# A change to a kernel

A Trainium2 kernel in raw Bass. Each change is traced through the code before it is run; then its result is given, and at the end why.

## The inputs

From the reference program:

~~~python
D_MODEL = 1024
BATCH = 1
SEQ = 256
DEPTH = 2
N_A_LAYERS = DEPTH // 2
N_B_LAYERS = DEPTH - N_A_LAYERS
N_DENSE_LAYERS = (DEPTH + 1) // 2
N_MOE_LAYERS = DEPTH // 2
SB_HEADS = 16
SB_HEAD_DIM = D_MODEL // SB_HEADS
MLA_HEADS = 16
Q_LORA_RANK = 384
KV_LORA_RANK = 256
QK_NOPE_DIM = 64
QK_ROPE_DIM = 32
V_HEAD_DIM = 64
ROPE_THETA = 10000.0
D_FF_DENSE = 2816
N_EXPERTS = 8
TOP_K = 2
D_FF_EXPERT = 3584
Q_BLOCK = 128
EXPERT_BLOCK = 128
EPS = 1e-6
kernel_name = "yoco_stickbreak_mla_moe_trunk"
_drawn_inputs = setup_inputs
def setup_inputs(seed: int = 0) -> dict:
    key = jax.random.key(seed)
    ks = iter(jax.random.split(key, 32))
    def w(shape, fan_in):
        return jax.random.normal(next(ks), shape, jnp.float32) * (fan_in ** -0.5)
    def g(shape):
        return 1.0 + 0.02 * jax.random.normal(next(ks), shape, jnp.float32)
    sb_w = SB_HEADS * SB_HEAD_DIM
    return {
        "x": jax.random.normal(next(ks), (BATCH, SEQ, D_MODEL), jnp.float32),
        "g_mix": g((DEPTH, D_MODEL)),
        "g_ffn": g((DEPTH, D_MODEL)),
        "sb_w_qkv": w((N_A_LAYERS, D_MODEL, 3 * sb_w), D_MODEL),
        "sb_w_o": w((N_A_LAYERS, sb_w, D_MODEL), sb_w),
        "kv_g_src": g((D_MODEL,)),
        "kv_w_a": w((D_MODEL, KV_LORA_RANK + QK_ROPE_DIM), D_MODEL),
        "kv_g_a": g((KV_LORA_RANK,)),
        "kv_w_b": w((KV_LORA_RANK, MLA_HEADS * (QK_NOPE_DIM + V_HEAD_DIM)), KV_LORA_RANK),
        "kv_g_k_nope": g((QK_NOPE_DIM,)),
        "kv_g_k_pe": g((QK_ROPE_DIM,)),
        "mla_w_q_a": w((N_B_LAYERS, D_MODEL, Q_LORA_RANK), D_MODEL),
        "mla_g_q_a": g((N_B_LAYERS, Q_LORA_RANK)),
        "mla_w_q_b": w((N_B_LAYERS, Q_LORA_RANK, MLA_HEADS * (QK_NOPE_DIM + QK_ROPE_DIM)), Q_LORA_RANK),
        "mla_g_q_nope": g((N_B_LAYERS, QK_NOPE_DIM)),
        "mla_g_q_pe": g((N_B_LAYERS, QK_ROPE_DIM)),
        "mla_w_o": w((N_B_LAYERS, MLA_HEADS * V_HEAD_DIM, D_MODEL), MLA_HEADS * V_HEAD_DIM),
        "ffn_w_gate": w((N_DENSE_LAYERS, D_MODEL, D_FF_DENSE), D_MODEL),
        "ffn_w_up": w((N_DENSE_LAYERS, D_MODEL, D_FF_DENSE), D_MODEL),
        "ffn_w_down": w((N_DENSE_LAYERS, D_FF_DENSE, D_MODEL), D_FF_DENSE),
        "moe_w_router": w((N_MOE_LAYERS, D_MODEL, N_EXPERTS), D_MODEL),
        "moe_b_router": 0.01 * jax.random.normal(next(ks), (N_MOE_LAYERS, N_EXPERTS), jnp.float32),
        "moe_w_gate": w((N_MOE_LAYERS, N_EXPERTS, D_MODEL, D_FF_EXPERT), D_MODEL),
        "moe_w_up": w((N_MOE_LAYERS, N_EXPERTS, D_MODEL, D_FF_EXPERT), D_MODEL),
        "moe_w_down": w((N_MOE_LAYERS, N_EXPERTS, D_FF_EXPERT, D_MODEL), D_FF_EXPERT),
    }
def setup_inputs(seed=0):
    import zlib
    import numpy as np
    out = dict(_drawn_inputs(seed))
    spreads = {}
    factors = {'kv_g_src': 8.0,
     'kv_g_a': 6.13,
     'kv_g_k_nope': 8.0,
     'kv_g_k_pe': 8.0,
     'mla_g_q_a': 6.618,
     'mla_g_q_nope': 8.0,
     'mla_g_q_pe': 8.0,
     'moe_b_router': 101.207}
    for name, (base, spread) in spreads.items():
        noise = np.random.default_rng([zlib.crc32(name.encode()), seed]).standard_normal(out[name].shape)
        drawn = base * np.exp(spread * noise) if base else spread * noise
        out[name] = __import__('jax').numpy.asarray(drawn.astype(out[name].dtype))
    for name, factor in factors.items():
        out[name] = (out[name] * factor).astype(out[name].dtype)
    return out
~~~

## The kernel

This version passes the check below. Parts that the changes do not touch are left out, as marked.

~~~python
from contextlib import ExitStack
import concourse.bass as bass
from concourse import mybir
ALL = slice(None)
F32 = mybir.dt.float32
F32R = mybir.dt.float32r
I32 = mybir.dt.int32
U32 = mybir.dt.uint32
ALU = mybir.AluOpType
ACT = mybir.ActivationFunctionType
AXX = mybir.AxisListType.X
P = 128
D = 1024
S = 256
T = S // P
KD = D // P
HEADS = 16
HD = 64
ROPE = 32
QK = HD + ROPE
RQ = 384
RKV = 256
FD = 2816
FT = FD // P
FE = 3584
NE = 8
CH = 512
NC = FE // CH
EPS = 1e-6
# ... lines 30 to 35 stand in the diff
G_MIX0, G_FFN0, G_KV, G_MIX1, G_FFN1, G_KVA, G_QA, G_KN, G_QN = 0, 8, 16, 24, 32, 40, 42, 45, 46
NG = 47
# ... lines 38 to 75 left out
def build(nc, x_d, gains_d, gpe_d, rope_d, gffn1_d, wr_d, br_d, w, eg, eu, ed, out_d):
    pre = plan(w)
    NPRE = len(pre)
    first = {}
# ... lines 80 to 82 left out
    NI = len(item_units)
    assert NI % RAW == 0 and NI % HI == 0 and NI % LO == 0
    with ExitStack() as ctx:
# ... lines 86 to 98 left out
        def sem(name):
            return ctx.enter_context(nc.semaphore(name))
# ... lines 101 to 104 left out
        xs = put("xs", [P, T, D])
        xTh = put("xTh", [P, KD, S], F32R)
        xTl = put("xTl", [P, KD, S], F32R)
        ident = put("ident", [P, P])
        ones = put("ones", [P, P])
        before = put("before", [P, P])
# ... lines 111 to 120 left out
        eps = put("eps", [P, 1])
        one = put("one", [P, 1])
        ss = put("ss", [P, 4])
        rt = put("rt", [P, 4])
# ... lines 125 to 144 left out
        kva, qa = put("kva", [P, T, RKV + ROPE], off=o), put("qa", [P, T, RQ], off=o + 2304)
# ... lines 146 to 153 left out
        (gbc, iota, onehot, ST, xgh, xgl, sl, hb, hTh, hTl, ysb, lg, mv, mi, ix, is1, is2, msk, gte, pex, ged,
         posm, cnt, rank, sel, slot, gt, ef, junk, tab) = lay(
            ("gbc", [P, D], F32), ("iota", [P, P], F32), ("onehot", [P, T, P], F32), ("ST", [P, S], F32),
            ("xgh", [P, KD, P], F32R), ("xgl", [P, KD, P], F32R), ("sl", [P, 2, CH], F32), ("hb", [P, 2, CH], F32),
            ("hTh", [P, 2, CH], F32R), ("hTl", [P, 2, CH], F32R), ("ysb", [P, D], F32),
# ... lines 159 to 172 stand in the diff
        spm_ready, expo_ready, att_exp, att_ready = sem("spm_ready"), sem("expo_ready"), sem("att_exp"), sem("att_ready")
        oT_raw, oTh_ready, oT_ready = sem("oT_raw"), sem("oTh_ready"), sem("oT_ready")
        x_added = sem("x_added")
        silu_ready, h_ready, fTh_ready, fT_ready = (sem("silu_ready"), sem("h_ready"),
                                                              sem("fTh_ready"), sem("fT_ready"))
        low_out, low_scaled, lowT_raw, lowTh_ready, lowT_ready = (
            sem("low_out"), sem("low_scaled"), sem("lowT_raw"), sem("lowTh_ready"), sem("lowT_ready"))
        kvb_out, qb_out = sem("kvb_out"), sem("qb_out")
        kq_normed, kqT_raw, qT_out, kT_out = sem("kq_normed"), sem("kqT_raw"), sem("qT_out"), sem("kT_out")
        sc_ready, max_ready, p_exp, p_ready = sem("sc_ready"), sem("max_ready"), sem("p_exp"), sem("p_ready")
        pT_raw, pT_ready, mask_ready = sem("pT_raw"), sem("pT_ready"), sem("mask_ready")
# ... lines 184 to 195 stand in the diff
                n *= s
            return n
# ... lines 198 to 203 left out
        class Units:
            def __init__(self, one_unit):
                self.n, self.one_unit = 0, one_unit
            def until(self, n):
                while self.n < min(n, NPRE):
                    self.one_unit(self.n, self.n, unit_floats(self.n))
                    self.n += 1
# ... lines 211 to 216 stand in the diff
                dst = shape_unit(raw[u % RAW], size(dims), *dims)
                if isinstance(src, list):
                    for m, part in enumerate(src):
                        sp.dma_start(dst[:, :, m, :], part).then_inc(raw_landed[u % RAW], 16)
                else:
                    sp.dma_start(dst, src).then_inc(raw_landed[u % RAW], 16)
            def load_item(j, e):
                for i, (kind, c, q) in enumerate(item_units):
                    s = (NPRE + i) % RAW
                    sp.wait_ge(lo_ready, j * NI + (NPRE + i - RAW + 1))
# ... lines 227 to 238 left out
            sp.wait_ge(route_ready, 1)
            over = sp.value_load(tab[0:1, 1:2], min_val=0, max_val=OVER)
            with sp.If(over > 0):
# ... lines 242 to 248 stand in the diff
        def landed(eng, u, j=None):
            s = u % RAW
            tails = sum(pre[v][0] == "tail" for v in range(s, min(u + 1, NPRE), RAW))
            uses = 16 * (u // RAW + 1 + tails)
# ... lines 253 to 259 stand in the diff
            def round_unit(u, n, floats, j=None):
                landed(act, n, j)
                if j is None and u >= HI:
                    act.wait_ge(units_used, u - HI + 1)
                elif j is not None:
                    act.wait_ge(units_used, j * NI + (n - HI + 1))
                act.activation(hi[n % HI][:, 0:floats], raw[n % RAW][:, 0:floats], ACT.Copy).then_inc(hi_ready, 1)
            units = Units(round_unit)
# ... lines 268 to 273 stand in the diff
                    if n:
                        act.wait_ge(units_used, norm_after[n])
                    for k in (2 * b, 2 * b + 1):
                        got = act.activation(xTh[:, k, :], ps[:, 4 + b, (k % 2) * S:(k % 2 + 1) * S], ACT.Copy,
                                             scale=gains[:, g + k:g + k + 1])
# ... lines 279 to 286 stand in the diff
                act.wait_ge(units_used, first["qkv"] + 2 * c + 2)
                b = 4 * (c % 2)
                if c < 4:
                    dst = (qT if c < 2 else kT)[:, 4 * (c % 2):4 * (c % 2) + 4, :]
                    act.activation(dst, ps[:, b:b + 4, 0:S], ACT.Copy, scale=HD ** -0.5 if c < 2 else 1.0).then_inc(qkv_out, 1)
                else:
                    act.activation(v1[:, :, (c - 4) * CH:(c - 3) * CH], ps[:, b:b + T, :], ACT.Copy).then_inc(qkv_out, 1)
            def log_part(h):
# ... lines 295 to 297 left out
                act.activation(ln_[:, h % 4, :], ab[:, h % 4, :], ACT.Exp, scale=-1.0).then_inc(act_done, 1)
                act.wait_ge(act_done, 2 * h + 2)
                act.activation(ln_[:, h % 4, :], ln_[:, h % 4, :], ACT.Ln, bias=one[:]).then_inc(lnp_ready, 1)
# ... lines 301 to 303 left out
            def head_out(layer, p):
                act.wait_ge(oT_raw, 8 * layer + p + 1)
                act.activation(xTh[:, p, :], ps[:, 4 + p % 2, 0:S], ACT.Copy).then_inc(oTh_ready, 1)
            for i in range(HEADS + 4):
                if i < HEADS:
                    log_part(i)
                if 2 <= i < HEADS + 2:
                    att_part(i - 2)
# ... lines 312 to 318 stand in the diff
                nt = 4 if c < 5 else 2
                last = first["gate"] + 4 * c + (3 if c < 5 else 1)
                units.until(last + 4)
                act.wait_ge(units_used, last + 1)
                if c:
                    act.wait_ge(h_ready, c)
                b = 4 * (c % 2)
# ... lines 326 to 338 stand in the diff
                                     scale=gains[:, G_KVA + k:G_KVA + k + 1])
            got.then_inc(lowTh_ready, 1)
            for q in range(2):
                units.until(first["kvb"] + q + 4)
                act.wait_ge(units_used, first["kvb"] + q + 1)
                for n in range(2):
                    for t in range(T):
# ... lines 346 to 349 left out
                        act.activation(kf[:, t, hs, 0:HD], src[:, :, 0:HD], ACT.Copy).then_inc(kvb_out, 1)
            norm_transposed(3, G_MIX1)
# ... lines 352 to 358 stand in the diff
                                     scale=gains[:, G_QA + k:G_QA + k + 1])
            got.then_inc(lowTh_ready, 1)
            for q in range(3):
                units.until(first["qb"] + q + 4)
                act.wait_ge(units_used, first["qb"] + q + 1)
# ... lines 364 to 372 stand in the diff
                act.activation(qT2[0:QK, 2 * g:2 * g + 2, :], ps[0:QK, (2 * g) % 8, :].rearrange("p (h s) -> p h s", h=2),
                               ACT.Copy, scale=gains[0:QK, G_QN:G_QN + 1]).then_inc(qT_out, 1)
            scale = float(QK) ** -0.5
            def p_part(h):
                act.wait_ge(max_ready, h + 1)
                act.activation(pm[:, h % 4, 0:P], pm[:, h % 4, 0:P], ACT.Exp, scale=scale, bias=nm[:, h, 0:1],
                               accum_out=sm[:, h, 0:1]).then_inc(p_exp, 1)
                act.activation(pm[:, h % 4, P:384], pm[:, h % 4, P:384], ACT.Exp, scale=scale, bias=nm[:, h, 1:2],
                               accum_out=sm[:, h, 1:2]).then_inc(p_exp, 1)
            def pt_part(h):
                act.wait_ge(pT_raw, h + 1)
                act.activation(pt[:, h % 4, :], ps[:, 6 + h % 2, 0:384], ACT.Copy).then_inc(pT_ready, 1)
            for i in range(HEADS + 4):
                if i < HEADS:
                    p_part(i)
                if 2 <= i < HEADS + 2:
                    pt_part(i - 2)
# ... lines 390 to 427 stand in the diff
            def after(ins):
                steps[0] += 1
                ins.then_inc(dve_done, 1)
                dve.wait_ge(dve_done, steps[0])
            def subtract_unit(u, n, floats, j=None):
                dve.wait_ge(hi_ready, n + 1 if j is None else j * NI + (n + 1))
                dve.tensor_tensor(lo[n % LO][:, 0:floats], raw[n % RAW][:, 0:floats],
                                  hi[n % HI][:, 0:floats].bitcast(F32), ALU.subtract).then_inc(lo_ready, 1)
            units = Units(subtract_unit)
            def reciprocal_root(k, cols):
# ... lines 438 to 447 stand in the diff
            def norm_transposed(n, g):
                for b in range(4):
                    dve.wait_ge(xTh_ready, 4 * n + b + 1)
                    for k in (2 * b, 2 * b + 1):
                        got = dve.scalar_tensor_tensor(
                            out=xTl[:, k, :], in0=ps[:, 4 + b, (k % 2) * S:(k % 2 + 1) * S], scalar=gains[:, g + k:g + k + 1],
                            in1=xTh[:, k, :].bitcast(F32), op0=ALU.mult, op1=ALU.subtract)
# ... lines 455 to 465 stand in the diff
            dve.tensor_tensor(wrl[:], wr[:], wrh[:].bitcast(F32), ALU.subtract).then_inc(wr_ready, 1)
            normalise(1)
# ... lines 468 to 471 left out
            def softplus_part(h):
                dve.wait_ge(lnp_ready, h + 1)
                dve.scalar_tensor_tensor(out=spb[:, h % 4, :], in0=ps[:, h % 4, 0:384], scalar=0.0, in1=ln_[:, h % 4, :],
                                         op0=ALU.max, op1=ALU.add).then_inc(sp_ready, 1)
            def head_out(layer, p):
                dve.wait_ge(oTh_ready, 8 * layer + p + 1)
                dve.tensor_tensor(xTl[:, p, :], ps[:, 4 + p % 2, 0:S], xTh[:, p, :].bitcast(F32),
                                  ALU.subtract).then_inc(oT_ready, 1)
# ... lines 480 to 489 left out
            for c in range(6):
# ... lines 491 to 496 left out
                b = 4 * (c % 2)
                dve.tensor_tensor(hm[:, 0:nt, :], sg[:, 0:nt, :], ps[:, b:b + nt, S:2 * S], ALU.mult).then_inc(h_ready, 1)
                dve.wait_ge(fTh_ready, c + 1)
                dve.tensor_tensor(fTl[:, 4 * c:4 * c + nt, :], hm[:, 0:nt, :], fTh[:, 4 * c:4 * c + nt, :].bitcast(F32),
                                  ALU.subtract).then_inc(fT_ready, 1)
            units.until(first["down"] + 11 + 3)
            add_projection(1, "down", 11)
            normalise(3)
            norm_transposed(2, G_KV)
            units.until(first["kva"] + 1 + 4)
            dve.wait_ge(low_out, 1)
            for t in range(T):
                after(dve.tensor_tensor_reduce(ra[:].rearrange("p h r -> p (h r)")[:, 0:RKV], kva[:, t, 0:RKV], kva[:, t, 0:RKV],
# ... lines 510 to 512 left out
            dve.engine_nop().then_inc(sumsq_ready, 1)
            reciprocal_root(4, 4)
            for t in range(T):
                dve.tensor_scalar(kva[:, t, 0:RKV], kva[:, t, 0:RKV], rs[:, t:t + 1], None, ALU.mult).then_inc(low_scaled, 1)
                after(dve.scalar_tensor_tensor(out=ra[:, t, :], in0=kva[:, t, RKV:RKV + ROPE], scalar=rs[:, 2 + t:3 + t],
                                               in1=gpe[:, 0, :], op0=ALU.mult, op1=ALU.mult))
            def rotate(dst, src, other, t, heads):
                cos = rope[:, t, 0, :].unsqueeze(1).to_broadcast([P, heads, ROPE])
                sin = rope[:, t, 1, :].unsqueeze(1).to_broadcast([P, heads, ROPE])
                half = ROPE // 2
# ... lines 523 to 550 left out
            dve.engine_nop().then_inc(sumsq_ready, 1)
            reciprocal_root(5, T)
            for t in range(T):
                dve.tensor_scalar(qa[:, t, :], qa[:, t, :], rs[:, t:t + 1], None, ALU.mult).then_inc(low_scaled, 1)
# ... lines 555 to 557 left out
            dve.engine_nop().then_inc(sumsq_ready, 1)
# ... lines 559 to 566 left out
            dve.wait_ge(rms_ready, 6)
# ... lines 568 to 576 left out
            dve.engine_nop().then_inc(sumsq_ready, 1)
            dve.wait_ge(rms_ready, 7)
# ... lines 579 to 586 left out
            for g in range(8):
                dve.wait_ge(kqT_raw, 2 * g + 2)
                dve.tensor_scalar(kT2[0:QK, 2 * g:2 * g + 2, :],
                                  ps[0:QK, (2 * g + 1) % 8, :].rearrange("p (h s) -> p h s", h=2),
                                  gains[0:QK, G_KN:G_KN + 1], None, ALU.mult).then_inc(kT_out, 1)
            dve.wait_ge(mask_ready, 1)
            def max_part(h):
# ... lines 594 to 597 left out
                dve.tensor_scalar(nm[:, h, :], mx[:, h, :], -float(QK) ** -0.5, None, ALU.mult).then_inc(max_ready, 1)
            def share_part(h):
                dve.wait_ge(p_exp, 2 * h + 2)
                after(dve.reciprocal(rc[:, h, :], sm[:, h, :]))
                dve.tensor_scalar(pm[:, h % 4, 0:P], pm[:, h % 4, 0:P], rc[:, h, 0:1], None, ALU.mult).then_inc(p_ready, 1)
                dve.tensor_scalar(pm[:, h % 4, P:384], pm[:, h % 4, P:384], rc[:, h, 1:2], None,
                                  ALU.mult).then_inc(p_ready, 1)
# ... lines 605 to 615 left out
            dve.wait_ge(xT_raw, 20)
# ... lines 617 to 626 left out
            dve.tensor_tensor(ged[:, :, 0], mv[:, :, 1], mv[:, :, 0], ALU.subtract).then_inc(gap_ready, 1)
# ... lines 628 to 631 left out
            dve.tensor_tensor(msk[:], is1[:], is2[:], ALU.add).then_inc(msk_ready, 1)
# ... lines 633 to 647 left out
            for e in range(NE):
                after(dve.tensor_tensor(rank[:, e + 1:e + 2], rank[:, e:e + 1], cnt[:, e:e + 1], ALU.add))
            for r in range(OVER):
# ... lines 651 to 663 stand in the diff
            after(dve.tensor_scalar(ef[:, 0:1], rank[:, NE:NE + 1], float(NE), None, ALU.add))
# ... lines 665 to 706 stand in the diff
                pool.memset(tile[:], value).then_inc(ones_set, 1)
            pool.wait_ge(ones_set, 7)
# ... lines 709 to 713 left out
            pool.affine_select(out=ntri[:], in_=ntri[:], compare_op=ALU.is_ge, fill=0.0, base=0,
                               pattern=[[-1, P]], channel_multiplier=1).then_inc(consts_ready, 1)
# ... lines 716 to 727 left out
            pool.memset(mask[:], 0.0).then_inc(pool_done, 1)
            pool.wait_ge(pool_done, 1)
# ... lines 730 to 736 stand in the diff
        def _(pe):
            def three(out, a, b, start, stop):
                pe.matmul(out, a[0], b[0], start=start, stop=False, skip_group_check=True)
                pe.matmul(out, a[0], b[1], start=False, stop=False, skip_group_check=True)
                return pe.matmul(out, a[1], b[0], start=False, stop=stop, skip_group_check=True)
# ... lines 742 to 754 stand in the diff
            def projection(name, a_h, a_l, tiles, wait_rows):
                for q in range(tiles // 2):
                    wh, wl = split(first[name] + q)
                    for kk in range(2):
                        k = 2 * q + kk
                        wait_rows(k)
                        for t in range(T):
                            for half in range(2):
                                got = three(ps[:, 2 * t + half, :], both(a_h, a_l, ALL, k, slice(t * P, t * P + P)),
                                            both(wh, wl, ALL, kk, slice(half * CH, half * CH + CH)), k == 0, k == tiles - 1)
# ... lines 765 to 777 stand in the diff
                            if c < 4:
                                got = three(ps[:, b + m, 0:S], both(wh, wl, ALL, kk, slice(m * P, m * P + P)),
# ... lines 780 to 783 left out
                    got.then_inc(units_used, 1)
# ... lines 785 to 798 left out
            def v_part(layer, h, values, probs, ready):
                p, r = h // 2, slice(HD * (h % 2), HD * (h % 2) + HD)
                pe.wait_ge(ready, h + 1)
# ... lines 802 to 808 left out
            for i in range(HEADS + 3):
# ... lines 810 to 812 left out
                    sum_part(i - 2)
                if i >= 3:
# ... lines 815 to 821 stand in the diff
                    pe.wait_ge(h_ready, c - 1)
                u0 = first["gate"] + 4 * c
                if c < 5:
# ... lines 825 to 830 stand in the diff
                                    got = three(ps[:, b + m, n * S:(n + 1) * S], both(wh, wl, ALL, kk, slice(m * P, m * P + P)),
                                                both(xTh, xTl, ALL, k, slice(0, S)), k == 0 and n == 0, k == 7)
                            got.then_inc(units_used, 1)
                else:
                    for q in range(2):
                        wh, wl = split(u0 + q)
                        for m in range(2):
                            for kk in range(4):
                                for n in range(2):
                                    k = 4 * q + kk
                                    got = three(ps[:, b + m, n * S:(n + 1) * S], both(wh, wl, ALL, kk, n, slice(m * P, m * P + P)),
                                                both(xTh, xTl, ALL, k, slice(0, S)), k == 0 and n == 0, k == 7)
                        got.then_inc(units_used, 1)
# ... lines 844 to 853 stand in the diff
                            got = three(ps[:, bank + t, 0:cols], both(a_h, a_l, ALL, k, slice(t * P, t * P + P)),
                                        both(wh, wl, ALL, kk, slice(0, cols)), k == 0, k == 7)
                    got.then_inc(units_used, 1)
            def low_transposed(src, tiles, scaled):
                pe.wait_ge(low_scaled, scaled)
                for k in range(tiles):
                    for t in range(T):
# ... lines 861 to 867 stand in the diff
                wh, wl = split(first["kvb"] + q)
                for n in range(2):
                    for t in range(T):
                        for k in range(2):
                            got = three(ps[:, (4 if q == 0 else 0) + 2 * n + t, :], both(cTh, cTl, ALL, k, slice(t * P, t * P + P)),
                                        both(wh, wl, ALL, k, slice(n * CH, n * CH + CH)), k == 0, k == 1)
# ... lines 874 to 882 stand in the diff
                wh, wl = split(first["qb"] + q)
# ... lines 884 to 889 left out
                got.then_inc(units_used, 1)
# ... lines 891 to 922 left out
            projection("mlo", xTh, xTl, KD, lambda k: pe.wait_ge(oT_ready, 8 + k + 1))
            transpose_x(4)
            pe.wait_ge(xT_ready, 20)
# ... lines 926 to 935 left out
            pe.matmul(ps[:, 1, 2 * NE:3 * NE], ones[:], msk[:, 0, :], start=True, stop=False)
# ... lines 937 to 955 stand in the diff
                    done[0] += 1
                    pe.wait_ge(lo_ready, j * NI + (n + 1))
                    return halves(n, kind)
                def hidden(c, n):
                    for q in range(2):
# ... lines 961 to 964 left out
                        got.then_inc(units_used, 1)
                def turn(c):
                    pe.wait_ge(eh_ready, j * NC + (c + 2))
                    pe.wait_ge(ehT_ready, j * NC + (c + 1))
                    for q in range(2):
                        for k in range(2):
                            i = 2 * q + k
# ... lines 972 to 979 stand in the diff
                        for k in range(2):
# ... lines 981 to 985 left out
                        got.then_inc(units_used, 1)
                for c in range(NC):
                    pe.wait_ge(eh_ready, j * NC + max(c, 1))
# ... lines 989 to 1006 stand in the diff
    ang = np.arange(S, dtype=np.float32)[:, None] * freq[None, :]
# ... lines 1008 to 1037 left out
~~~

## The check

Each version is built for the chip and then run in the instruction-level simulator with its race detector on. The run must end, and the outputs must be finite and agree with the reference within bounds. A version can fail by a data race, a semaphore race, a deadlock, NaN or inf, wrong values, a read of memory that it has not written, or a refusal by the build. The simulator fills memory that was never written with NaN and refuses most reads of bytes that still belong to an earlier tile.

## Change 1, to the kernel above

~~~diff
--- before.py
+++ after.py
@@ -30,6 +30,7 @@
 FAR = 4096.0
 OVER = S * 2 // (P + 1)
 ITEMS = NE + OVER
+FILLS = 7
 NEG = -1e30
 UNIT = 2048
 RAW, HI, LO = 7, 3, 3
@@ -159,14 +160,15 @@
             ("lg", [P, T, NE], F32), ("mv", [P, T, 8], F32), ("mi", [P, T, 8], U32), ("ix", [P, T, 8], F32),
             ("is1", [P, T, NE], F32), ("is2", [P, T, NE], F32), ("msk", [P, T, NE], F32), ("gte", [P, T, NE], F32),
             ("pex", [P, T], F32), ("ged", [P, T, 4], F32), ("posm", [P, T, NE], F32), ("cnt", [P, NE], F32),
-            ("rank", [P, NE + 1], F32), ("sel", [P, OVER, NE], F32), ("slot", [P, T, ITEMS], F32),
-            ("gt", [P, T, ITEMS], F32), ("ef", [P, 8], F32), ("junk", [P, NE], F32), ("tab", [P, 8], I32))
+            ("rank", [P, NE + 1], F32), ("sel", [P, OVER, NE], F32), ("slot", [P, T, ITEMS + 1], F32),
+            ("gt", [P, T, ITEMS + 1], F32), ("ef", [P, 8], F32), ("junk", [P, NE], F32), ("tab", [P, 8], I32))
         ps = ctx.enter_context(nc.psum_tensor("ps", [P, 8, CH], F32))
         raw_landed = [sem(f"raw_landed{i}") for i in range(RAW)]
         hi_ready, lo_ready, units_used = sem("hi_ready"), sem("lo_ready"), sem("units_used")
-        consts_in, x_in, ones_set, consts_ready = sem("consts_in"), sem("x_in"), sem("ones_set"), sem("consts_ready")
+        consts_in, ones_set, consts_ready = sem("consts_in"), sem("ones_set"), sem("consts_ready")
+        x_in = [sem(f"x_in{t}") for t in range(T)]
         dve_done, act_done, pool_done = sem("dve_done"), sem("act_done"), sem("pool_done")
-        sumsq_ready, rms_ready, xs_ready = sem("sumsq_ready"), sem("rms_ready"), sem("xs_ready")
+        sumsq_ready, squares_ready, rms_ready, xs_ready = sem("sumsq_ready"), sem("squares_ready"), sem("rms_ready"), sem("xs_ready")
         xT_raw, xTh_ready, xT_ready = sem("xT_raw"), sem("xTh_ready"), sem("xT_ready")
         qkv_out = sem("qkv_out")
         z_ready, lnp_ready, sp_ready = sem("z_ready"), sem("lnp_ready"), sem("sp_ready")
@@ -184,12 +186,10 @@
         logits_ready, wr_ready, gap_ready, gexp_ready = sem("logits_ready"), sem("wr_ready"), sem("gap_ready"), sem("gexp_ready")
         msk_ready, pos_ready, route_ready, gbc_in, iota_ready = (
             sem("msk_ready"), sem("pos_ready"), sem("route_ready"), sem("gbc_in"), sem("iota_ready"))
-        onehot_ready, gath_ready, xgh_ready, xg_ready, ST_raw, ST_ready = (
-            sem("onehot_ready"), sem("gath_ready"), sem("xgh_ready"), sem("xg_ready"), sem("ST_raw"), sem("ST_ready"))
+        onehot_ready, xgh_ready, aux_filled, aux_read = sem("onehot_ready"), sem("xgh_ready"), sem("aux_filled"), sem("aux_read")
         esilu_ready, eh_ready, ehT_raw, ehTh_ready, ehT_ready = (
             sem("esilu_ready"), sem("eh_ready"), sem("ehT_raw"), sem("ehTh_ready"), sem("ehT_ready"))
-        ysb_ready, back_ready, back_added, out_done = (
-            sem("ysb_ready"), sem("back_ready"), sem("back_added"), sem("out_done"))
+        ysb_ready, out_done = sem("ysb_ready"), sem("out_done")
         def size(dims):
             n = 1
             for s in dims:
@@ -211,6 +211,8 @@
         block = ctx.enter_context(nc.Block())
         @block.sync
         def _(sp):
+            for t in range(T):
+                sp.dma_start(x[:, t, :], x_d[t * P:(t + 1) * P, :]).then_inc(x_in[t], 16)
             for u, (_, dims, src) in enumerate(pre):
                 if u >= RAW:
                     sp.wait_ge(lo_ready, u - RAW + 1)
@@ -242,7 +244,7 @@
                 with sp.Fori(0, over) as r:
                     e = sp.value_load(tab[0:1, bass.ds(r + 2, 1)], min_val=0, max_val=NE - 1)
                     load_item(r + NE, e)
-            sp.wait_ge(back_added, over * 4 + (4 * NE + 1))
+            sp.wait_ge(aux_read, over * FILLS + (NE * FILLS + 6))
             for t in range(T):
                 sp.dma_start(out_d[t * P:(t + 1) * P, :], x[:, t, :]).then_inc(out_done, 16)
             sp.wait_ge(out_done, 16 * T)
@@ -253,7 +255,6 @@
             eng.wait_ge(raw_landed[s], uses if j is None else j * (16 * NI // RAW) + uses)
         @block.scalar
         def _(act):
-            act.dma_start(x[:], x_d.rearrange("(t p) d -> p t d", p=P)).then_inc(x_in, 16)
             for dst, src in ((gains[:], gains_d), (gpe[:], gpe_d), (rope[:], rope_d.rearrange("(t p) a r -> p t a r", p=P)),
                              (wr[:], wr_d.rearrange("(k p) e -> p k e", p=P)), (br[:], br_d.partition_broadcast(P))):
                 act.dma_start(dst, src).then_inc(consts_in, 16)
@@ -268,6 +269,17 @@
             def root(k, cols):
                 act.wait_ge(sumsq_ready, k)
                 act.activation(rt[:, 0:cols], ss[:, 0:cols], ACT.Sqrt, bias=eps[:]).then_inc(rms_ready, 1)
+            def mean_squares(n, k):
+                for t in range(T):
+                    if n:
+                        act.wait_ge(x_added, T * (n - 1) + t + 1)
+                        act.wait_ge(xT_raw, 4 * (n if n < 3 else n))
+                    else:
+                        act.wait_ge(x_in[t], 16)
+                    act.activation(xs[:, t, :], x[:, t, :], ACT.Square, scale=D ** -0.5,
+                                   accum_out=ss[:, t:t + 1]).then_inc(squares_ready, 1)
+                act.wait_ge(squares_ready, T * (n + 1))
+                act.activation(rt[:, 0:T], ss[:, 0:T], ACT.Sqrt, bias=eps[:]).then_inc(rms_ready, 1)
             def norm_transposed(n, g):
                 for b in range(4):
                     act.wait_ge(xT_raw, 4 * n + b + 1)
@@ -279,8 +291,8 @@
                     got.then_inc(xTh_ready, 1)
             act.wait_ge(consts_ready, 1)
             act.wait_ge(consts_in, 16 * 5)
+            mean_squares(0, 1)
             units.until(3)
-            root(1, T)
             norm_transposed(0, G_MIX0)
             for c in range(6):
                 units.until(2 * c + 5)
@@ -312,7 +324,7 @@
                 if i >= 5 and i % 2 == 1:
                     head_out(0, (i - 5) // 2)
             units.until(first["gate"] + 2)
-            root(2, T)
+            mean_squares(1, 2)
             units.until(first["gate"] + 3)
             norm_transposed(1, G_FFN0)
             for c in range(6):
@@ -326,13 +338,14 @@
                 act.activation(sg[:, 0:nt, :], ps[:, b:b + nt, 0:S], ACT.Silu).then_inc(silu_ready, 1)
                 act.wait_ge(h_ready, c + 1)
                 act.activation(fTh[:, 4 * c:4 * c + nt, :], hm[:, 0:nt, :], ACT.Copy).then_inc(fTh_ready, 1)
+            units.until(first["down"] + 11 + 2)
+            mean_squares(2, 3)
             units.until(first["down"] + 11 + 3)
-            root(3, T)
             norm_transposed(2, G_KV)
             units.until(first["kva"] + 1 + 4)
             act.wait_ge(units_used, first["kva"] + 2)
             act.activation(kva[:], ps[:, 0:T, 0:RKV + ROPE], ACT.Copy).then_inc(low_out, 1)
-            root(4, 4)
+            root(1, 4)
             act.wait_ge(lowT_raw, 1)
             for k in range(2):
                 got = act.activation(cTh[:, k, :], ps[:, 2, k * S:(k + 1) * S], ACT.Copy,
@@ -352,7 +365,7 @@
             units.until(first["qa"] + 1 + 4)
             act.wait_ge(units_used, first["qa"] + 2)
             act.activation(qa[:], ps[:, 0:T, 0:RQ], ACT.Copy).then_inc(low_out, 1)
-            root(5, T)
+            root(2, T)
             act.wait_ge(lowT_raw, 2)
             for k in range(3):
                 got = act.activation(aTh[:, k, :], ps[:, 2 + k // 2, (k % 2) * S:(k % 2 + 1) * S], ACT.Copy,
@@ -364,9 +377,9 @@
                 b = 2 * (q % 2) + 4
                 flat = q2[:].rearrange("p t h d -> p t (h d)")
                 act.activation(flat[:, :, q * CH:(q + 1) * CH], ps[:, b:b + T, :], ACT.Copy).then_inc(qb_out, 1)
-            act.wait_ge(sumsq_ready, 6)
+            act.wait_ge(sumsq_ready, 3)
             act.activation(r16[:, 0:2, :], s16[:, 0:2, :], ACT.Sqrt, bias=eps[:]).then_inc(rms_ready, 1)
-            act.wait_ge(sumsq_ready, 7)
+            act.wait_ge(sumsq_ready, 4)
             act.activation(r16[:, 0:4, :], s16[:, 0:4, :], ACT.Sqrt, bias=eps[:]).then_inc(rms_ready, 1)
             for g in range(8):
                 act.wait_ge(kqT_raw, 2 * g + 1)
@@ -390,38 +403,48 @@
                 if i >= 5 and i % 2 == 1:
                     head_out(1, (i - 5) // 2)
             units.until(NPRE)
-            root(8, T)
+            mean_squares(3, 8)
             act.dma_start(gbc[:], gffn1_d.partition_broadcast(P)).then_inc(gbc_in, 16)
             norm_transposed(4, G_FFN1)
             act.wait_ge(gap_ready, 1)
             act.activation(pex[:], ged[:, :, 0], ACT.Exp).then_inc(gexp_ready, 1)
             act.wait_ge(route_ready, 1)
             items = act.value_load(tab[0:1, 0:1], min_val=NE, max_val=ITEMS)
-            act.nop().then_inc(ysb_ready, 1)
+            def gather_hi(half, fill, n, j):
+                act.wait_ge(aux_filled, fill)
+                if n is not None:
+                    act.wait_ge(units_used, n)
+                act.activation(xgh[:, 4 * half:4 * half + 4, :], ps[:, 7, :].rearrange("p (k s) -> p k s", s=P),
+                               ACT.Copy).then_inc(xgh_ready, 1)
+            def take_y(n):
+                act.wait_ge(units_used, n)
+                act.activation(ysb[:], ps[:, 4:6, :].rearrange("p b n -> p (b n)"), ACT.Copy).then_inc(ysb_ready, 1)
+            for half in range(2):
+                gather_hi(half, half + 1, None, None)
             with act.Fori(0, items) as j:
                 done = [0]
                 def item_until(n):
                     while done[0] < n:
                         round_unit(None, NPRE + done[0], UNIT, j)
                         done[0] += 1
-                item_until(3)
-                act.wait_ge(gath_ready, j + 1)
-                act.activation(xgh[:], ps[:, 6:8, :].rearrange("p b (k s) -> p (b k) s", s=P), ACT.Copy).then_inc(xgh_ready, 1)
                 def h_hi(c):
                     act.wait_ge(ehT_raw, j * NC + (c + 1))
                     act.activation(hTh[:, c % 2, :], ps[:, 6, :], ACT.Copy).then_inc(ehTh_ready, 1)
+                item_until(2)
+                take_y(j * NI + NPRE)
                 for c in range(NC):
                     if c:
-                        item_until(6 * c + 3)
+                        item_until(6 * c + 2)
                         h_hi(c - 1)
-                    item_until(6 * c + 5 if c else 7)
+                    item_until(6 * c + 4 if c else 6)
                     act.wait_ge(units_used, j * NI + (NPRE + (6 * c + 2 if c else 4)))
                     act.wait_ge(eh_ready, j * NC + max(c, 1))
                     act.activation(sl[:, c % 2, :], ps[:, 2 * (c % 2), :], ACT.Silu).then_inc(esilu_ready, 1)
+                gather_hi(0, j * FILLS + 8, j * NI + (NPRE + 38), j)
                 item_until(NI)
                 h_hi(NC - 1)
-                act.wait_ge(units_used, j * NI + (NPRE + NI))
-                act.activation(ysb[:], ps[:, 4:6, :].rearrange("p b n -> p (b n)"), ACT.Copy).then_inc(ysb_ready, 1)
+                gather_hi(1, j * FILLS + 9, None, j)
+            take_y(items * NI + NPRE)
         @block.vector
         def _(dve):
             steps = [0]
@@ -438,10 +461,6 @@
                 dve.wait_ge(rms_ready, k)
                 after(dve.reciprocal(rs[:, 0:cols], rt[:, 0:cols]))
             def normalise(k):
-                for t in range(T):
-                    got = dve.tensor_tensor_reduce(xs[:, t, :], x[:, t, :], x[:, t, :], 1.0 / D, 0.0, ALU.mult, ALU.add,
-                                                   ss[:, t:t + 1])
-                got.then_inc(sumsq_ready, 1)
                 reciprocal_root(k, T)
                 for t in range(T):
                     dve.tensor_scalar(xs[:, t, :], x[:, t, :], rs[:, t:t + 1], None, ALU.mult).then_inc(xs_ready, 1)
@@ -455,11 +474,11 @@
                     got.then_inc(xT_ready, 1)
             def add_projection(n, name, count):
                 dve.wait_ge(units_used, first[name] + count)
-                dve.tensor_tensor(x[:].rearrange("p t d -> p (t d)"), x[:].rearrange("p t d -> p (t d)"),
-                                  ps[:, 0:4, :].rearrange("p b n -> p (b n)"), ALU.add).then_inc(x_added, 1)
-                dve.wait_ge(x_added, n + 1)
+                for t in range(T):
+                    dve.tensor_tensor(x[:, t, :], x[:, t, :], ps[:, 2 * t:2 * t + 2, :].rearrange("p b n -> p (b n)"),
+                                      ALU.add).then_inc(x_added, 1)
+                dve.wait_ge(x_added, T * (n + 1))
             dve.wait_ge(consts_ready, 1)
-            dve.wait_ge(x_in, 16)
             dve.wait_ge(consts_in, 16 * 5)
             dve.tensor_copy(wrh[:], wr[:]).then_inc(wr_ready, 1)
             dve.wait_ge(wr_ready, 1)
@@ -651,13 +670,16 @@
                 after(dve.scalar_tensor_tensor(out=sel[:, r, :], in0=rank[:, 0:NE], scalar=float(r), in1=cnt[:],
                                                op0=ALU.is_equal, op1=ALU.mult))
             after(dve.tensor_copy(slot[:, :, 0:NE], posm[:]))
-            after(dve.tensor_copy(gt[:, :, 0:NE], gte[:]))
+            after(dve.memset(slot[:, :, ITEMS:], -1.0))
+            after(dve.memset(gt[:, :, 0:1], 0.0))
+            after(dve.memset(ST[:], 0.0))
+            after(dve.tensor_copy(gt[:, :, 1:NE + 1], gte[:]))
             for r in range(OVER):
                 for t in range(T):
                     after(dve.tensor_tensor_reduce(junk[:], posm[:, t, :], sel[:, r, :], 1.0, -float(P), ALU.mult, ALU.add,
                                                    slot[:, t, NE + r:NE + r + 1]))
                     after(dve.tensor_tensor_reduce(junk[:], gte[:, t, :], sel[:, r, :], 1.0, 0.0, ALU.mult, ALU.add,
-                                                   gt[:, t, NE + r:NE + r + 1]))
+                                                   gt[:, t, NE + r + 1:NE + r + 2]))
                 after(dve.tensor_tensor_reduce(junk[:], iota8[:], sel[:, r, :], 1.0, 0.0, ALU.mult, ALU.add,
                                                ef[:, 2 + r:3 + r]))
             after(dve.tensor_copy(ef[:, 1:2], rank[:, NE:NE + 1]))
@@ -665,42 +687,58 @@
             dve.tensor_copy(tab[:, 0:2 + OVER], ef[:, 0:2 + OVER]).then_inc(route_ready, 1)
             dve.wait_ge(route_ready, 1)
             items = dve.value_load(tab[0:1, 0:1], min_val=NE, max_val=ITEMS)
-            for counts_from_one in (eh_ready, ehT_ready, back_added):
+            for counts_from_one in (eh_ready, ehT_ready):
                 dve.nop().then_inc(counts_from_one, 1)
+            def build_onehot(col):
+                for t in range(T):
+                    got = dve.tensor_scalar(onehot[:, t, :], iota[:], slot[:, t, col], None, ALU.is_equal)
+                got.then_inc(onehot_ready, 1)
+            def gather_lo(half, ready, fill):
+                dve.wait_ge(xgh_ready, ready)
+                dve.tensor_tensor(xgl[:, 4 * half:4 * half + 4, :], ps[:, 7, :].rearrange("p (k s) -> p k s", s=P),
+                                  xgh[:, 4 * half:4 * half + 4, :].bitcast(F32), ALU.subtract).then_inc(aux_read, 1)
+            def add_back(n, fill, col):
+                t, half = n // 2, n % 2
+                dve.wait_ge(aux_filled, fill)
+                xo = x[:, t, half * CH:(half + 1) * CH]
+                dve.scalar_tensor_tensor(out=xo, in0=ps[:, 7, :], scalar=gt[:, t, col], in1=xo,
+                                         op0=ALU.mult, op1=ALU.add).then_inc(aux_read, 1)
+            build_onehot(slice(0, 1))
+            for half in range(2):
+                gather_lo(half, half + 1, half + 1)
             with dve.Fori(0, items) as j:
-                for t in range(T):
-                    got = dve.tensor_scalar(onehot[:, t, :], iota[:], slot[:, t, bass.ds(j, 1)], None, ALU.is_equal)
-                got.then_inc(onehot_ready, 1)
                 done = [0]
                 def item_until(n):
                     while done[0] < n:
                         subtract_unit(None, NPRE + done[0], UNIT, j)
                         done[0] += 1
-                item_until(3)
-                dve.wait_ge(xgh_ready, j + 1)
-                dve.tensor_tensor(xgl[:], ps[:, 6:8, :].rearrange("p b (k s) -> p (b k) s", s=P), xgh[:].bitcast(F32),
-                                  ALU.subtract).then_inc(xg_ready, 1)
-                dve.wait_ge(ST_raw, j + 1)
-                dve.tensor_copy(ST[:], ps[:, 4, 0:S]).then_inc(ST_ready, 1)
                 def h_lo(c):
                     dve.wait_ge(ehTh_ready, j * NC + (c + 1))
                     dve.tensor_tensor(hTl[:, c % 2, :], ps[:, 6, :], hTh[:, c % 2, :].bitcast(F32),
                                       ALU.subtract).then_inc(ehT_ready, 1)
                 for c in range(NC):
                     if c:
-                        item_until(6 * c + 3)
+                        item_until(6 * c + 2)
                         h_lo(c - 1)
-                    item_until(6 * c + 5 if c else 7)
+                    else:
+                        item_until(4)
+                    if c < 2:
+                        add_back(2 * c, j * FILLS + (3 + 2 * c), bass.ds(j, 1))
+                    if c == 2:
+                        dve.wait_ge(aux_filled, j * FILLS + 7)
+                        dve.tensor_copy(ST[:], ps[:, 7, 0:S]).then_inc(aux_read, 1)
+                        build_onehot(bass.ds(j + 1, 1))
+                    item_until(6 * c + 4 if c else 6)
                     dve.wait_ge(esilu_ready, j * NC + (c + 1))
                     dve.tensor_tensor(hb[:, c % 2, :], sl[:, c % 2, :], ps[:, 2 * (c % 2) + 1, :], ALU.mult).then_inc(eh_ready, 1)
+                    if c < 2:
+                        add_back(2 * c + 1, j * FILLS + (4 + 2 * c), bass.ds(j, 1))
+                gather_lo(0, j * 2 + 3, None)
                 item_until(NI)
                 h_lo(NC - 1)
-                for n in range(4):
-                    t, half = n // 2, n % 2
-                    dve.wait_ge(back_ready, j * 4 + (n + 1))
-                    xo = x[:, t, half * CH:(half + 1) * CH]
-                    dve.scalar_tensor_tensor(out=xo, in0=ps[:, 6 + n % 2, :], scalar=gt[:, t, bass.ds(j, 1)], in1=xo,
-                                             op0=ALU.mult, op1=ALU.add).then_inc(back_added, 1)
+                gather_lo(1, j * 2 + 4, None)
+            for n in range(4):
+                add_back(n, items * FILLS + (3 + n), bass.ds(items, 1))
         @block.gpsimd
         def _(pool):
             for tile, value in ((ident, 0.0), (ones, 1.0), (before, 1.0), (ntri, -1.0), (nones, -1.0), (eps, EPS), (one, 1.0)):
@@ -730,7 +768,7 @@
             v = mask[:].rearrange("p (b n) -> p b n", b=3)[:, 0:3:2, :]
             pool.affine_select(out=v, in_=v, compare_op=ALU.is_ge, fill=NEG, base=0,
                                pattern=[[0, 2], [-1, P]], channel_multiplier=1).then_inc(mask_ready, 1)
-            pool.wait_ge(x_added, 3)
+            pool.wait_ge(x_added, 3 * T)
             pool.iota(iota[:], pattern=[[1, P]], base=0, channel_multiplier=0,
                       allow_small_or_imprecise_dtypes=True).then_inc(iota_ready, 1)
         @block.tensor
@@ -742,13 +780,13 @@
             def both(h, l, *at):
                 return h[at], l[at]
             def transpose_x(n):
-                pe.wait_ge(xs_ready, 2 * (n if n < 3 else n - 1) + 2)
-                for b in range(4):
-                    for k in (2 * b, 2 * b + 1):
-                        for t in range(T):
-                            o = (k % 2) * S + t * P
-                            got = pe.transpose(ps[:, 4 + b, o:o + P], xs[:, t, k * P:(k + 1) * P], ident[:])
-                    got.then_inc(xT_raw, 1)
+                for t in range(T):
+                    pe.wait_ge(xs_ready, T * (n if n < 3 else n - 1) + t + 1)
+                    for k in range(KD):
+                        o = (k % 2) * S + t * P
+                        got = pe.transpose(ps[:, 4 + k // 2, o:o + P], xs[:, t, k * P:(k + 1) * P], ident[:])
+                        if t == T - 1 and k % 2:
+                            got.then_inc(xT_raw, 1)
             def split(u):
                 pe.wait_ge(lo_ready, u + 1)
                 return halves(u)
@@ -765,13 +803,13 @@
                     got.then_inc(units_used, 1)
             pe.wait_ge(consts_ready, 1)
             transpose_x(0)
-            pe.wait_ge(xT_ready, 4)
             for c in range(6):
                 b = 4 * (c % 2)
                 if c >= 2:
                     pe.wait_ge(qkv_out, c - 1)
                 for q in range(2):
                     wh, wl = split(first["qkv"] + 2 * c + q)
+                    pe.wait_ge(xT_ready, 2 * q + 2)
                     for m in range(4 if c < 4 else T):
                         for kk in range(4):
                             k = 4 * q + kk
@@ -815,7 +853,6 @@
                     v_part(0, i - 3, lambda t, h: v1[:, t, h * HD:(h + 1) * HD], att, att_ready)
             projection("sbo", xTh, xTl, KD, lambda k: pe.wait_ge(oT_ready, k + 1))
             transpose_x(1)
-            pe.wait_ge(xT_ready, 8)
             for c in range(6):
                 b = 4 * (c % 2)
                 if c >= 2:
@@ -825,6 +862,7 @@
                     for n in range(2):
                         for q in range(2):
                             wh, wl = split(u0 + 2 * n + q)
+                            pe.wait_ge(xT_ready, 4 + 2 * q + 2)
                             for m in range(4):
                                 for kk in range(4):
                                     k = 4 * q + kk
@@ -844,10 +882,10 @@
             pe.wait_ge(h_ready, 5)
             projection("down", fTh, fTl, FT, lambda k: pe.wait_ge(fT_ready, k // 4 + 1))
             transpose_x(2)
-            pe.wait_ge(xT_ready, 12)
-            def low(name, cols, a_h, a_l, bank):
+            def low(name, cols, a_h, a_l, bank, norm):
                 for q in range(2):
                     wh, wl = split(first[name] + q)
+                    pe.wait_ge(xT_ready, 4 * norm + 2 * q + 2)
                     for t in range(T):
                         for kk in range(4):
                             k = 4 * q + kk
@@ -861,7 +899,7 @@
                         o = (k % 2) * S + t * P
                         got = pe.transpose(ps[:, 2 + k // 2, o:o + P], src[:, t, k * P:(k + 1) * P], ident[:])
                 got.then_inc(lowT_raw, 1)
-            low("kva", RKV + ROPE, xTh, xTl, 0)
+            low("kva", RKV + ROPE, xTh, xTl, 0, 2)
             low_transposed(kva, 2, 2)
             pe.wait_ge(lowT_ready, 1)
             for q in range(2):
@@ -874,9 +912,8 @@
                 got.then_inc(units_used, 1)
             pe.wait_ge(kvb_out, 4)
             transpose_x(3)
-            pe.wait_ge(xT_ready, 16)
             pe.wait_ge(kvb_out, 8)
-            low("qa", RQ, xTh, xTl, 0)
+            low("qa", RQ, xTh, xTl, 0, 3)
             low_transposed(qa, 3, 4)
             pe.wait_ge(lowT_ready, 2)
             for q in range(3):
@@ -937,19 +974,26 @@
             pe.matmul(ps[:, 1, 2 * NE:3 * NE], ones[:], msk[:, 1, :], start=False, stop=True).then_inc(pos_ready, 1)
             pe.wait_ge(route_ready, 1)
             items = pe.value_load(tab[0:1, 0:1], min_val=NE, max_val=ITEMS)
+            def gather(half, fill, onehots):
+                if fill is not None:
+                    pe.wait_ge(aux_read, fill)
+                pe.wait_ge(onehot_ready, onehots)
+                for kk in range(4):
+                    k = 4 * half + kk
+                    for t in range(T):
+                        got = pe.matmul(ps[:, 7, kk * P:(kk + 1) * P], xs[:, t, k * P:(k + 1) * P], onehot[:, t, :],
+                                        start=t == 0, stop=t == T - 1)
+                got.then_inc(aux_filled, 1)
+            def back(n, fill, ys):
+                t, half = n // 2, n % 2
+                pe.wait_ge(aux_read, fill)
+                pe.wait_ge(ysb_ready, ys)
+                pe.matmul(ps[:, 7, :], ST[:, t * P:(t + 1) * P], ysb[:, half * CH:(half + 1) * CH],
+                          start=True, stop=True).then_inc(aux_filled, 1)
+            gather(0, None, 1)
+            gather(1, 1, 1)
             with pe.Fori(0, items) as j:
-                pe.wait_ge(onehot_ready, j + 1)
-                pe.wait_ge(back_added, j * 4 + 1)
-                for k in range(KD):
-                    for t in range(T):
-                        got = pe.matmul(ps[:, 6 + k // 4, (k % 4) * P:(k % 4 + 1) * P], xs[:, t, k * P:(k + 1) * P],
-                                        onehot[:, t, :], start=t == 0, stop=t == T - 1)
-                got.then_inc(gath_ready, 1)
-                pe.wait_ge(ysb_ready, j + 1)
-                for t in range(T):
-                    got = pe.transpose(ps[:, 4, t * P:(t + 1) * P], onehot[:, t, :], ident[:])
-                got.then_inc(ST_raw, 1)
-                pe.wait_ge(xg_ready, j + 1)
+                pe.wait_ge(aux_read, j * FILLS + 2)
                 done = [0]
                 def item_split(kind):
                     n = NPRE + done[0]
@@ -972,8 +1016,6 @@
                             got = pe.transpose(ps[:, 6, i * P:(i + 1) * P], hb[:, c % 2, 2 * P * q + k:2 * P * (q + 1):2], ident[:])
                     got.then_inc(ehT_raw, 1)
                 def down(c):
-                    if c == 0:
-                        pe.wait_ge(ST_ready, j + 1)
                     pe.wait_ge(ehT_ready, j * NC + (c + 2))
                     for q in range(2):
                         wh, wl = item_split("down")
@@ -989,18 +1031,25 @@
                     hidden(c, 0)
                     if c:
                         turn(c - 1)
+                    if c < 2:
+                        back(2 * c, j * FILLS + (2 + 2 * c), j + 1)
+                    if c == 2:
+                        pe.wait_ge(aux_read, j * FILLS + 6)
+                        for t in range(T):
+                            got = pe.transpose(ps[:, 7, t * P:(t + 1) * P], onehot[:, t, :], ident[:])
+                        got.then_inc(aux_filled, 1)
+                    if c == NC - 1:
+                        gather(0, j * FILLS + 7, j + 2)
                     hidden(c, 1)
+                    if c < 2:
+                        back(2 * c + 1, j * FILLS + (3 + 2 * c), j + 1)
                     if c:
                         down(c - 1)
                 turn(NC - 1)
+                gather(1, j * FILLS + 8, j + 2)
                 down(NC - 1)
-                pe.wait_ge(ysb_ready, j + 2)
-                for n in range(4):
-                    t, half = n // 2, n % 2
-                    if n >= 2:
-                        pe.wait_ge(back_added, j * 4 + n)
-                    pe.matmul(ps[:, 6 + n % 2, :], ST[:, t * P:(t + 1) * P], ysb[:, half * CH:(half + 1) * CH],
-                              start=True, stop=True).then_inc(back_ready, 1)
+            for n in range(4):
+                back(n, items * FILLS + (2 + n), items + 1)
 def rope_table():
     import numpy as np
     freq = np.float32(10000.0) ** (-np.arange(0, ROPE, 2, dtype=np.float32) / np.float32(ROPE))
~~~

### Trace

1. The hunks in order.
- Constants: `FILLS = 7`; `slot` and `gt` grow by one column.
- Semaphores: `x_in` becomes one per tile; `squares_ready`, `aux_filled`, `aux_read` are new; `gath_ready`, `xg_ready`, `ST_raw`, `ST_ready`, `back_ready`, `back_added` go.
- sync: loads `x` by tile; the final wait is on `aux_read`.
- ACT: `mean_squares` squares `x` into `xs`, with sums in `ss`. It replaces `root` for the four model norms, and `sumsq_ready` targets are renumbered 1 to 4. An `until` is added before the third norm.
- ACT item loop: `gather_hi` from bank 7, `take_y` from banks 4 and 5.
- DVE: `normalise` loses its reduction, `add_projection` goes by tile, and routing adds memsets of `slot`, `gt`, `ST`. The item loop is pipelined through bank 7.
- Pool: `x_added` target 6.
- PE: `transpose_x` by tile, later `xT_ready` waits, and `gather`/`back` through bank 7.

2. Input load. Each `x_in[t]` receives one 16, and ACT waits `x_in[t]` at 16 before reading tile t. DVE first reads `x` in `normalise(1)`, after `rms_ready` 1, which follows both squares on ACT. The removed DVE wait is covered through that chain.

3. Norm counters. `squares_ready` reaches 2, 4, 6, 8, matching `T * (n + 1)`. `rms_ready` is raised by norms 1, 2, 3, then `root(1, 4)` gives 4, `root(2, T)` gives 5, the two head roots give 6 and 7, and `mean_squares(3, 8)` gives 8. The DVE nops raise `sumsq_ready` to 1, 2, 3, 4 in the same order. The counts agree.

4. Does `mean_squares(3, 8)` overwrite `xs` too early, since it waits `xT_raw` 12 while `transpose_x(3)` brings it to 16? ACT has already executed `norm_transposed(3, G_MIX1)`, whose last wait is 4*3+3+1 = 16. The overwrite follows those transposes.

5. `transpose_x` by tile. For n=0 the waits are 1 and 2, for n=3 they are 5 and 6, and for n=4 they are 7 and 8. `xT_raw` rises at t=1 for k=1, 3, 5, 7, four times. The `xT_ready` waits for qkv are 2 and 4, for gate 6 and 8, for kva 10 and 12, for qa 14 and 16. Each value covers four k columns per q, since one increment covers two. Those c=0 matmuls use banks 0 to 3 while ACT and DVE read banks 4 to 7.

6. ACT now waits on `x_added` inside the norm, where before it waited on `sumsq_ready`. Both come from DVE after the residual add. Can DVE reach each add with the units that ACT has rounded by then? The third norm prints both sides. ACT:
`units.until(first["down"] + 11 + 2)`
`mean_squares(2, 3)`
`units.until(first["down"] + 11 + 3)`.
DVE, unchanged:
`units.until(first["down"] + 11 + 3)`
`add_projection(1, "down", 11)`
`normalise(3)`.

7. Let D = `first["down"]`. `until(n)` handles units while `self.n < n`, so ACT stops after unit D+12, with `hi_ready` at D+13. Only `round_unit` raises `hi_ready`, once per unit. DVE's `until(D+14)` must handle unit D+13, and `subtract_unit` executes `dve.wait_ge(hi_ready, n + 1)`, a wait for D+14.

8. ACT meanwhile is in `mean_squares(2, 3)` with t=0: `act.wait_ge(x_added, T * (n - 1) + t + 1)` = 2*1+0+1 = 3. After `add_projection(0, ...)` the count is 2, and the third increment is the tile 0 add of `add_projection(1, "down", 11)`. That add stands behind DVE's `until(D+14)`. So ACT waits for `x_added` 3 from DVE, and DVE waits for `hi_ready` D+14 from ACT, whose unit D+13 comes after the norm.

9. Could an earlier ACT `until` already have covered unit D+13? In the gate loop the last is `units.until(last + 4)` with last = first["gate"] + 21, so units up to gate+24. Rounding D+13 also needs `units_used` at D+13-3+1 = D+11, that is, all eleven down units consumed. The `down` projection consumes `fTh` and `fTl`, which ACT and DVE fill within that gate loop, so ACT cannot have rounded it before leaving the loop. Does `min(n, NPRE)` clamp both sides? Units kva, kvb, qa, qb and mlo are still used afterwards through `first[...]`, and ACT later does `until(first["kva"] + 1 + 4)`. The body of `plan` is left out, but the staged `until` calls put those units after down. The clamp does not make D+13 disappear.

10. Another engine cannot break the cycle. PE finishes down unit D+10 with `units_used` D+11, then waits `xs_ready` 5 in `transpose_x(2)`. Sync only feeds `raw`. Each engine queue is in order, so DVE cannot pass its wait.

11. The second norm for comparison: ACT does `units.until(first["gate"] + 2)`, then `mean_squares(1, 2)`. DVE's `until` before `add_projection(0, ...)` is among the lines left out, so that place is undecided.

12. The item loop, briefly. Per item the fills are 4 backs, 1 ST transpose and 2 gathers, which is 7 = `FILLS`. The preamble gives 2. The first `take_y` reads banks 4 and 5, which hold finite transposes, and `ST` and `gt` column 0 are zero, so the first backs add zero. The last one-hot column is index `items`, at most ITEMS, inside the grown `slot`, where -1 selects no row. The final `aux_read` is 2 + 7*items + 4 = 7*items + 6, and sync waits `over * FILLS + (NE * FILLS + 6)`, the same number.

13. ST reuse: PE waits `aux_read` at 7j+6, after the four adds have consumed the backs' results, before the ST transpose. DVE's copy to `ST` therefore follows the matmuls that read the old one. The bank 7 handoffs alternate `aux_filled` and `aux_read`.

14. Weighing: the counters and the new pipeline close where printed. The ACT and DVE order before the third norm forms a cycle that no timing avoids, and it is met before the item loop. The forecast is a deadlock there, between `x_added` 3 and `hi_ready` D+14.

Verdict before the run: it deadlocks (chance of passing: 4 in 100).

### Result

The version deadlocked.

~~~text
DeadlockException: Deadlock detected!
simulate(): machine quiescent with 41 timeline(s) still parked — deadlock:
  core 0 I-1260: parked on SemWait { wait: SyncWait { sync_type: semaphore, id: 136, ant_name: Some("x_added"), wait_mode: sem_ge_imm, wait_value: Some(3), wait_reg: None }, receive_overhead_ns: 4 }
  core 0 I-2058: parked on SemWait { wait: SyncWait { sync_type: semaphore, id: 107, ant_name: Some("hi_ready"), wait_mode: sem_ge_imm, wait_value: Some(52), wait_reg: None }, receive_overhead_ns: 7 }
  core 0 I-265: parked on SemWait { wait: SyncWait { sync_type: semaphore, id: 108, ant_name: Some("lo_ready"), wait_mode: sem_ge_imm, wait_value: Some(52), wait_reg: None }, receive_overhead_ns: 0 }
  core 0 I-3019: parked on SemWait { wait: SyncWait { sync_type: semaphore, id: 149, ant_name: Some("kqT_raw"), wait_mode: sem_ge_imm, wait_value: Some(16), wait_reg: None }, receive_overhead_ns: 35 }
  core 0 I-5245: parked on SemWait { wait: SyncWait { sync_type: semaphore, id: 121, ant_name: Some("xs_ready"), wait_mode: sem_ge_imm, wait_value: Some(5), wait_reg: None }, receive_overhead_ns: 29 }
[cut]
~~~

## Trying a fix

Steps 7 and 8 found this: ACT parks on `x_added` 3, and DVE parks on `hi_ready` 52, so D+14 = 52 and D = 38. ACT must round unit 51 before `mean_squares(2, 3)`. The second norm was passed, because count 3 lies beyond it.

~~~diff
--- before.py
+++ after.py
@@ -339,7 +339,6 @@
                 act.wait_ge(h_ready, c + 1)
                 act.activation(fTh[:, 4 * c:4 * c + nt, :], hm[:, 0:nt, :], ACT.Copy).then_inc(fTh_ready, 1)
-            units.until(first["down"] + 11 + 2)
+            units.until(first["down"] + 11 + 3)
             mean_squares(2, 3)
-            units.until(first["down"] + 11 + 3)
             norm_transposed(2, G_KV)
             units.until(first["kva"] + 1 + 4)
~~~

ACT now brings `hi_ready` to 52 before it waits for `x_added` 3. Rounding unit 51 needs `units_used` 49, which PE reaches at the end of the down projection without this norm. No buffer or count changes. The fourth norm and the item loop through bank 7 have not run yet; their printed counts close, including 7 fills per item, so what remains is mainly a hidden race or a left-out line. Chance of passing: 89 in 100.

The patched version passed the check.

The run bears out that, with DVE's target as it stands, ACT must finish the rounding through unit 51 before the squares; the patched version was not run on a chip. The patch cures the cycle and gives up only the early start of the third norm's squares, ahead of that unit. The fourth norm and the item loop passed with it, though no run tested those hunks alone. Lowering DVE's target before the add is another place to mend.

## Why change 1 failed

The deciding rule comes from the code: each engine executes its waits in program order, so a unit that DVE requires before the residual add must be rounded by ACT before ACT waits for that add.

In the earlier kernel ACT ran `until(first["down"] + 11 + 3)` before `root(3, T)`, so DVE always had its rounded unit. A chip would hang as well (not run).

The trace in hindsight. The forecast was right, and steps 6 to 8 decided it. Step 9 correctly ruled out earlier rounding, though its clamp argument rested on the left-out body of `plan`; the wait for 52 shows that DVE did reach unit D+13.

Step 11 left the second norm undecided because DVE's `until` is not printed; PE waiting for `xs_ready` 5 shows that norm was passed.

Step 12 is loose in "where -1 selects no row": the -1 memset covers only column ITEMS. With `items` below ITEMS, the column read comes from the reduce seeded with `-float(P)`, that is -128 if its `sel` row is zero, which selects no row either. The failing run never reached the item loop; the patched version passed through it.

To carry over. When a reduction moves from one engine to another that also feeds the first with staged units, compare both engines' `until` targets before the handoff: before it gives the signal that the producer waits for, the consumer must not need a unit that the producer prepares only after that wait.
